# A change to a kernel

A Trainium2 kernel in raw Bass. Each change is traced through the code before it is run; then its result is given, and at the end why.

## The inputs

From the reference program:

~~~python
D_MODEL = 1024
BATCH = 1
SEQ = 512
DEPTH = 2
DEC_BATCH = 1
DEC_SEQ = 32
PAST_LEN = 256
CHUNK = 64
HEAD_DIM = 64
H_A = 8
H_B = 4
H_C = 16
D_A = H_A * HEAD_DIM
D_B = H_B * 2 * HEAD_DIM
D_C = H_C * HEAD_DIM
IN_AB = 3 * D_A + 3 * D_B
IN_C = 3 * D_C + H_C
A_LEFT_CHUNKS = 8
A_PAST = A_LEFT_CHUNKS * CHUNK
A_BAND = A_PAST + CHUNK
REL_CLIP = 128
D_FF = 2816
N_SUB = 3
MACARON_W = 0.5
Q_BLOCK = 128
EPS = 1e-6
NEG_INF = -1e30
FORGET_BIAS_INIT = 3.0
ATTN_SCALE = HEAD_DIM ** -0.5
kernel_name = 'hybrid_chunk_stream_encoder_step'
_drawn_inputs = setup_inputs
def setup_inputs(seed: int = 0) -> dict:
    key = jax.random.key(seed)
    ks = jax.random.split(key, 32)
    n_even = (DEPTH + 1) // 2
    n_odd = DEPTH // 2
    a_win = min(A_PAST, PAST_LEN)
    def nrm(k, shape, s):
        return jax.random.normal(k, shape, jnp.float32) * s
    return {
        'x_prompt': nrm(ks[0], (BATCH, SEQ, D_MODEL), 1.0),
        'x_sample': nrm(ks[1], (DEC_BATCH, DEC_SEQ, D_MODEL), 1.0),
        'c_prompt': nrm(ks[2], (BATCH, D_MODEL), 1.0),
        'c_sample': nrm(ks[3], (DEC_BATCH, D_MODEL), 1.0),
        'cache_a_k': nrm(ks[4], (n_even, DEC_BATCH, a_win, H_A, HEAD_DIM), 1.0),
        'cache_a_v': nrm(ks[5], (n_even, DEC_BATCH, a_win, H_A, HEAD_DIM), 1.0),
        'cache_b_k': nrm(ks[6], (n_even, DEC_BATCH, PAST_LEN, H_B, 2 * HEAD_DIM), 1.0),
        'cache_b_v': nrm(ks[7], (n_even, DEC_BATCH, PAST_LEN, H_B, 2 * HEAD_DIM), 1.0),
        'cache_c_k': nrm(ks[8], (n_odd, DEC_BATCH, PAST_LEN, H_C, HEAD_DIM), 1.0),
        'cache_c_v': nrm(ks[9], (n_odd, DEC_BATCH, PAST_LEN, H_C, HEAD_DIM), 1.0),
        'cache_c_logf': jax.nn.log_sigmoid(FORGET_BIAS_INIT + nrm(ks[10], (n_odd, DEC_BATCH, PAST_LEN, H_C), 1.0)),
        'w_ada': nrm(ks[11], (DEPTH, D_MODEL, 3 * N_SUB * D_MODEL), 0.1 * D_MODEL ** -0.5),
        'b_ada': nrm(ks[12], (DEPTH, 3 * N_SUB * D_MODEL), 0.02),
        'norm_pre': 1.0 + nrm(ks[13], (DEPTH, N_SUB, D_MODEL), 0.05),
        'norm_post': 1.0 + nrm(ks[14], (DEPTH, N_SUB, D_MODEL), 0.05),
        'ffn_w_gate': nrm(ks[15], (DEPTH, 2, D_MODEL, D_FF), D_MODEL ** -0.5),
        'ffn_w_up': nrm(ks[16], (DEPTH, 2, D_MODEL, D_FF), D_MODEL ** -0.5),
        'ffn_w_down': nrm(ks[17], (DEPTH, 2, D_FF, D_MODEL), D_FF ** -0.5),
        'w_in_ab': nrm(ks[18], (n_even, D_MODEL, IN_AB), D_MODEL ** -0.5),
        'w_out_ab': nrm(ks[19], (n_even, D_A + D_B, D_MODEL), (D_A + D_B) ** -0.5),
        'relpos_a': nrm(ks[20], (n_even, H_A, 2 * REL_CLIP + 1), 0.2),
        'lambda_b': nrm(ks[21], (n_even, 4, HEAD_DIM), 0.1),
        'subln_b': 1.0 + nrm(ks[22], (n_even, 2 * HEAD_DIM), 0.05),
        'w_in_c': nrm(ks[23], (n_odd, D_MODEL, IN_C), D_MODEL ** -0.5),
        'b_f': FORGET_BIAS_INIT + nrm(ks[24], (n_odd, H_C), 0.5),
        'w_out_c': nrm(ks[25], (n_odd, D_C, D_MODEL), D_C ** -0.5),
    }
def setup_inputs(seed=0):
    import zlib
    import numpy as np
    out = dict(_drawn_inputs(seed))
    spreads = {}
    factors = {'relpos_a': 2.927}
    for name, (base, spread) in spreads.items():
        noise = np.random.default_rng([zlib.crc32(name.encode()), seed]).standard_normal(out[name].shape)
        drawn = base * np.exp(spread * noise) if base else spread * noise
        out[name] = __import__('jax').numpy.asarray(drawn.astype(out[name].dtype))
    for name, factor in factors.items():
        out[name] = (out[name] * factor).astype(out[name].dtype)
    return out
~~~

## The kernel

This version passes the check below. Parts that the changes do not touch are left out, as marked.

~~~python
from contextlib import ExitStack
import numpy as np
import concourse.bass as bass
from concourse import mybir
F32 = mybir.dt.float32
F32R = mybir.dt.float32r
I32 = mybir.dt.int32
ALU = mybir.AluOpType
ACT = mybir.ActivationFunctionType
AX = mybir.AxisListType
P = 128
DM = 1024
KT = DM // P
SEQ, DEC, PAST = 512, 32, 256
TOK = SEQ + DEC
HALF = TOK // 2
# ... lines 17 to 19 left out
QT = SEQ // P
D_FF = 2816
FT = D_FF // P
HD = 64
REL = 128
NSUB = 6
# ... lines 26 to 28 left out
PSLOTS = 4
NRAW, NREG = 4, 3
KIND = ["ffn", "ab", "ffn", "ffn", "c", "ffn"]
JOB = 512
JOB_U = 4
JB = JOB // P
# ... lines 35 to 39 left out
HEAD = 3
# ... lines 41 to 44 left out
DCH = ((0, 8), (8, 7), (15, 7))
# ... lines 46 to 52 left out
SCORE_STEPS = {0: 2, 2: 2, 4: 4, 8: 2}
TURN_STEPS = {"a": (4, 8, 12), "c": (4, 8, 12), "b": (5, 9, 13), None: (4, 8, 12)}
# ... lines 55 to 66 stand in the diff
    for first, n in jobs.items():
        if first <= step < first + JOB_U:
            return n, step - first
# ... lines 70 to 72 left out
class Plan:
    def __init__(self):
        self.units = {}
# ... lines 76 to 78 left out
        self.hl_last = {}
        self.splits = 0
        self.steps = 0
        self.regular = 0
        self.done = 0
        self.count = {}
    def load(self, name, tiles, split=True, hl=None, behind=None):
# ... lines 86 to 106 stand in the diff
            self.count[name, a] = self.done
    def after(self, name):
        return self.count[name, 1]
def head_order(kind, j):
    if kind == "ffn":
# ... lines 112 to 121 left out
def head_slots(j):
# ... lines 123 to 127 left out
    last = [("d", j - 1, 7, c) for c in range(3)]
# ... lines 129 to 134 left out
def plan():
# ... lines 136 to 140 left out
    for j, kind in enumerate(KIND):
        apart = head_slots(j)
        if kind == "ffn":
            seq = [(x, j, f) for f in range(FT) for x in "gu"]
            steps = {}
            for f, n in GU_JOBS[j].items():
                for q in range(JOB_U):
# ... lines 148 to 154 stand in the diff
                hl = ("l", c - 1) if m == 6 and c > 0 else None
                s.load(("d", j, m, c), DCH[c][1], hl=hl)
                piece(DN_JOBS[j], i)
            for a in (0, 1):
# ... lines 159 to 164 stand in the diff
            if kind == "c":
                s.load(("f", j), KT, hl=("f", 0))
            for st in range(8):
                for k in range(3):
                    hl, behind = apart.get(("q", j, st, k), (None, None))
# ... lines 170 to 182 left out
def program(nc, ins, outs):
# ... lines 184 to 187 left out
    ws = plan()
    U = ws.units
# ... lines 190 to 217 left out
    with ExitStack() as ctx:
        def sem(name):
            return ctx.enter_context(nc.semaphore(name))
        cursor = [((nc.sbuf_base + 63) // 64) * 64]
        def sb_at(name, shape, dt, offset):
            return nc.alloc_sbuf_tensor_at(name, shape, dt, offset=offset)
        def size(shape):
            return int(np.prod(shape[1:])) * 4
# ... lines 226 to 229 left out
        raw = sb("raw", [P, NRAW, KT, P])
# ... lines 231 to 234 left out
        h_hi = sb("h_hi", [P, KT, TOK], F32R)
        lo_at = cursor[0]
        h_lo = sb("h_lo", [P, KT, TOK], F32R)
# ... lines 238 to 240 left out
        work = sb("work", [P, 2, TOK])
        inv_wide = sb_at("inv_wide", [P, 2, P], F32, work_at)
        sums_at = cursor[0]
        sums = sb("sums", [P, 2, 3, HALF])
# ... lines 245 to 247 left out
        acc = sb("acc", [P, 2, JOB])
# ... lines 249 to 275 left out
        union = cursor[0]
        act_hi = sb("act_hi", [P, FT, TOK], F32R)
        act_lo = sb("act_lo", [P, FT, TOK], F32R)
        end = cursor[0]
        assert end <= nc.sbuf_usable_end, (end, nc.sbuf_usable_end)
        slot_hi = {("r", i): w_hi[:, i] for i in range(NREG)}
        slot_lo = {("r", i): w_lo[:, i] for i in range(NREG)}
        def slots(kind, n, at, cols=P):
            for i in range(n):
                hl = sb_at(f"{kind}_slot{i}", [P, 2, KT, cols], F32R, at + i * size([1, 2, KT, cols]))
                slot_hi[kind, i], slot_lo[kind, i] = hl[:, 0], hl[:, 1]
            return at + n * size([1, 2, KT, cols])
# ... lines 288 to 293 stand in the diff
        for i in range(4):
# ... lines 295 to 300 stand in the diff
            return s if len(s.shape) == 4 else s[:, 0:tiles, :]
# ... lines 302 to 307 stand in the diff
        norm_rows = sb_at("norm_rows", [96, P], F32, rows_at + 512)
        ada_rows = sb_at("ada_rows", [72, 2, P], F32, rows_at + 1024)
        lam_in = sb_at("lam_in", [P, 4, HD], F32, rows_at + 2048)
        rel_in = sb_at("rel_in", [8, 257], F32, rows_at + 3072)
        rel_rev = sb_at("rel_rev", [8, 384], F32, rows_at + 3072 + 1056)
# ... lines 313 to 355 left out
        ps_s = ctx.enter_context(nc.psum_tensor("ps_s", [P, 2, 512], F32))
# ... lines 357 to 360 left out
        def bank(b):
            return lin[:, b, 0:HALF]
        def half(a):
            return slice(a * HALF, (a + 1) * HALF)
# ... lines 365 to 386 left out
        unit_done = sem("unit_done")
        hi_done = sem("hi_done")
        hi_half = sem("hi_half")
        lo_done = sem("lo_done")
# ... lines 391 to 405 left out
        gate_read = sem("gate_read")
        prod_done = sem("prod_done")
        act_hi_done = sem("act_hi_done")
        act_lo_done = sem("act_lo_done")
# ... lines 410 to 423 left out
        x_done_p = sem("x_done_p")
        x_done_v = sem("x_done_v")
# ... lines 426 to 431 stand in the diff
        job_coef = sem("job_coef")
# ... lines 433 to 522 left out
        def stages(emit, kind, after_first=None):
# ... lines 524 to 616 left out
        def gu_items():
            return [(f, (a,)) for a in (0, 1) for f in range(HEAD)] + [(f, (0, 1)) for f in range(HEAD, FT)]
        items_gu = gu_items()
        def item_banks(i):
            f, halves = items_gu[i]
# ... lines 622 to 627 stand in the diff
            f, halves = items_gu[i]
            return pair(int(up)) if len(halves) == 2 else bank(2 * int(up) + i % 2)
        def hidden_work(i):
            f, halves = items_gu[i]
            return two(work[:, f % 2, :]) if len(halves) == 2 else work[:, f % 2, half(halves[0])]
        @block.sync
        def _(sp):
            def slot_free(u):
                if u["prev"] is None:
                    return
                prev = U[u["prev"]]
# ... lines 639 to 645 stand in the diff
                turn[0] += 1
                slot_free(u)
                sp.dma_start(raw[:, u["slot"], 0:u["tiles"], 0:cols], src).then_inc(raw_in[u["slot"]], 16)
            def load_ada():
                while turn[0] < len(ws.order) and ws.order[turn[0]][0] == "ada":
# ... lines 651 to 654 left out
                    sp.dma_start(raw[:, u["slot"], 0:KT, :].rearrange("p (k a) n -> p k (a n)", k=2),
                                 job_d(name[1], name[2])).then_inc(raw_in[u["slot"]], 16)
            turn = [0]
            sp.dma_start(c_rows[0:8, :], c_prompt.rearrange("g (k p) -> (g k) p", p=P)).then_inc(const_in, 16)
            sp.dma_start(c_rows[8:16, :], c_sample.rearrange("g (k p) -> (g k) p", p=P)).then_inc(const_in, 16)
# ... lines 660 to 662 left out
            for l in range(2):
                sp.dma_start(ada_rows[:, l, :], b_ada[l].rearrange("(f p) -> f p", p=P)).then_inc(const_in, 16)
# ... lines 665 to 674 left out
            for j, kind in enumerate(KIND):
                if kind == "ffn":
# ... lines 677 to 686 left out
                    for m, c in down_units():
                        k0, tiles = DCH[c]
                        load(("d", j, m, c), down_d[j][m, :, k0:k0 + tiles, :])
                        load_ada()
                else:
                    if kind == "c":
                        load(("f", j), wfl_d, 16)
                    for st in range(8):
                        t = st // 2 if kind == "ab" else st
                        first = 12 * (st % 2) + t if kind == "ab" else t
# ... lines 697 to 724 left out
        def _(pool):
# ... lines 726 to 812 left out
            def kv(st):
                if st.st < 8:
# ... lines 815 to 819 left out
                    if n == "c":
# ... lines 821 to 824 left out
                        if st.st == 0:
                            for c, landed in ((slice(0, SEQ), dk_in[0]), (slice(SEQ, SEQ + PAST + DEC), dk_rest)):
                                for hh in range(2):
                                    pool.dma_start(dk_b[:, 0, hh, c],
                                                   dec_rows[hh][:, c].broadcast_to([P, c.stop - c.start]))\
                                        .then_inc(landed, 16)
# ... lines 831 to 834 left out
                    pool.wait_ge(tr_out, st.at("tr") + (counts[st.kind][st.st + 1]["tr"] - counts[st.kind][st.st]["tr"]))
                    settle(pool)
# ... lines 837 to 847 stand in the diff
                        last_end(j)
                    continue
                pool.wait_ge(unit_done, ws.after(("d", j - 1, 7, 2)))
# ... lines 851 to 862 left out
        def _(pe):
            steps = [0]
            def out_part(j, m, k):
                u = U["o", j, m]
                if k == 0:
                    pe.wait_ge(lo_done, u["idx"] + 1)
                w_h, w_l = slot_hi[u["hl"]], slot_lo[u["hl"]]
# ... lines 870 to 877 left out
            def chunk(name, halves, out, hi, lo, k0=0, first=True, last=True, gradual=None, mid=None):
# ... lines 879 to 881 left out
                w_h, w_l = slot_hi[u["hl"]], slot_lo[u["hl"]]
                for k in range(u["tiles"]):
# ... lines 884 to 891 left out
                                                 stop=last and k == u["tiles"] - 1 and n == 2)
# ... lines 893 to 895 left out
            def pair_chunk(names, a, outs, gradual, mid):
                units = [U[name] for name in names]
# ... lines 898 to 1006 left out
            def head_bank(j, kind, a, i, name):
                if kind == "ffn":
                    item = HEAD * a + i // 2
                    up = name[0] == "u"
                    base = ITEMS * ffn_index(j)
# ... lines 1012 to 1033 left out
            def head(j, kind):
                names = head_order(kind, j)
                for a in (0, 1):
# ... lines 1037 to 1039 left out
                    for i, name in enumerate(names):
                        if i >= 2:
# ... lines 1042 to 1052 stand in the diff
                        if not up and f in sums_at:
                            turn_job(sums_at[f], j)
            def project(j, kind):
                base = ITEMS * ffn_index(j)
                sums_behind = {f + 4: n for f, n in DN_JOBS[j].items()} if kind == "ffn" else {}
                groups_of = out_order(kind, j)
                for part, group in enumerate(groups_of):
                    for i, (name, halves) in enumerate(group):
# ... lines 1061 to 1065 left out
                        for a in halves:
                            if c == 0:
                                if m >= 2:
                                    pe.wait_ge(sq_done, last_before(j, m - 2, a) + 1)
# ... lines 1070 to 1080 stand in the diff
                                mid[2] = {3 if kind == "ffn" else 2: lambda: spread(j, 0, 2)}
                            else:
                                mid[4] = {0: turn_first}
                            mid = mid.get(i)
                        chunk(name, halves, out, *src, k0=DCH[c][0] if kind == "ffn" else 0, first=c == 0,
                              last=kind != "ffn" or c == len(DCH) - 1, mid=mid)
# ... lines 1087 to 1093 left out
            nc.tensor.transpose(ps_s[:, 0, 16:112], norm_rows[:], ident[0:96, 0:96]).then_inc(const_tr, 1)
            nc.tensor.transpose(ps_s[:, 1, 0:72], ada_rows[:, 0, :], ident[0:72, 0:72])
            nc.tensor.transpose(ps_s[:, 1, 72:144], ada_rows[:, 1, :], ident[0:72, 0:72]).then_inc(const_tr, 1)
# ... lines 1097 to 1351 left out
            last = NSUB - 1
            for n, (src, a, t) in enumerate(nat_turns):
                if n == 0:
                    pe.wait_ge(y_done, last_before(last, 6, 1) + 1)
                elif n == 1:
                    pe.wait_ge(y_norm_v, y_norms(last, 0, KT - 1)[1])
# ... lines 1358 to 1363 left out
                if n == 3:
                    pe.wait_ge(y_done, last_before(last, 7, 1) + 1)
# ... lines 1366 to 1370 left out
        def _(act):
            def split(name):
                u = U[name]
                act.wait_ge(raw_in[u["slot"]], u["landed"])
                if u["hl_prev"] is not None:
# ... lines 1376 to 1383 stand in the diff
                    if u["hl_prev"] is not None:
                        act.wait_ge(unit_done, ws.after(u["hl_prev"]))
                t = slice(4 * part, 4 * part + 4)
                nc.scalar.activation(slot_hi[u["hl"]][:, t, :], raw[:, u["slot"], t, :], ACT.Copy)\
                    .then_inc(hi_done if part else hi_half, 1)
            def take(j, m, a):
                n = last_before(j, m, a)
                i = n - 2 * KT * j
# ... lines 1392 to 1401 stand in the diff
                        act.wait_ge(mean_done, 2 + 2 * j + b + 1)
                    elif q > 0:
                        act.wait_ge(sq_added, adds(j, b, q))
                    dst = square_slot(i)
# ... lines 1406 to 1411 left out
                for g, c, h in cols:
                    k = nc.scalar.activation(y[:, m, c], src[:, h], ACT.Identity,
                                             scale=co_gate[:, j % 2, m, g:g + 1], bias=zero[:, 0:1])
# ... lines 1415 to 1429 left out
            def hidden(j, a, tiles):
                for m in tiles:
                    act.wait_ge(pre_done, 2 * KT * j + KT * a + m + 1)
                    act.wait_ge(job_coef, JOB_POS[6 * j + m // JB] + 1)
# ... lines 1434 to 1437 left out
            def gate(j, i):
                base = ITEMS * ffn_index(j)
                f, halves = items_gu[i]
                act.wait_ge(unit_done, ws.count[("g", j, f), halves[-1]])
                if i >= 2:
                    act.wait_ge(act_lo_done, base + i - 1)
                elif j > 0:
                    act.wait_ge(mean_done, 2 + 2 * j)
                nc.scalar.activation(hidden_work(i), gate_out(i, False), ACT.Silu).then_inc(gate_read, 1)
            def act_part(j, i):
                base = ITEMS * ffn_index(j)
                f, halves = items_gu[i]
                act.wait_ge(prod_done, base + i + 1)
                if j == 0 and f == 8:
# ... lines 1452 to 1457 stand in the diff
                a, t = nat_last[n]
                r = rows(t)
                act.wait_ge(nat_ps, len(nat_first) + turn_of("x", n) + 1)
                nc.scalar.activation(x_nat[0:r, t, a * 512:a * 512 + 512], turn_to(turn_of("x", n))[0:r, :], ACT.Copy)\
                    .then_inc(nat_a, 1)
            def tail_ffn(j):
                take(j, 6, 0)
                if j + 1 == NSUB:
# ... lines 1466 to 1469 left out
                    act.wait_ge(unit_done, ws.count[("d", j, 7, 1), 1])
# ... lines 1471 to 1552 left out
            def head_ffn(j):
# ... lines 1554 to 1567 left out
                for i in range(HEAD, 2 * HEAD):
# ... lines 1569 to 1572 left out
                    if i == HEAD + 2:
                        split(("u", j, HEAD))
                    act_part(j, i)
            def gate_up(j):
# ... lines 1577 to 1586 stand in the diff
                act.wait_ge(pv_done, off["c"]["pv"] + (40 if kind == "c" else 0))
                load_table(2 * j + 1, ACT.Sqrt)
# ... lines 1589 to 1594 left out
            def project_ffn(j):
                names = [("d", j, m, c) for m, c in down_units()]
                load_table(2 * j + 1, ACT.Sqrt)
# ... lines 1598 to 1603 stand in the diff
                tail_ffn(j)
            act.wait_ge(const_tr, 1)
            nc.scalar.activation(silu_c[:].rearrange("p k g -> p g k"),
                                 ps_s[:, 0, 0:16].rearrange("p (g k) -> p g k", g=2), ACT.Silu).then_inc(silu_c_done, 1)
# ... lines 1608 to 1610 left out
            nc.scalar.activation(silu_first[:, 0:2], ps_s[:, 0, 0:16:KT], ACT.Silu).then_inc(silu_c_done, 1)
            act.wait_ge(pool_const, 9)
            for m in range(KT):
                if m in X_ACT:
                    act.wait_ge(xt_ps, m + 1)
                    nc.scalar.activation(x[:, m, :], turned_x0(m), ACT.Copy).then_inc(x_copied_a, 1)
# ... lines 1617 to 1770 left out
            def normed_hi(hd, src, src_dec):
# ... lines 1772 to 1774 left out
                nc.scalar.activation(o_hi[:, 4 + hd, SEQ:TOK], src_dec, ACT.Copy).then_inc(o_hi_done, 1)
            def empty_forget():
                for n, (dst, k) in enumerate(((lf_nat, 0), (dqT, 1))):
                    act.wait_ge(fl_ps, 2 + n)
                    nc.scalar.activation(dst[:, 0:QT, :], ps_s[:, k, 0:64].rearrange("p (t h) -> p t h", h=16),
                                         ACT.Copy).then_inc(fl_act, 1)
                    nc.scalar.activation(dst[0:DEC, QT, :], ps_s[0:DEC, k, 64:80], ACT.Copy).then_inc(fl_act, 1)
# ... lines 1782 to 1792 left out
        def _(dve):
            def split(name):
# ... lines 1795 to 1802 stand in the diff
                    dve.wait_ge(hi_done, u["idx"] + 1)
                else:
# ... lines 1805 to 1807 left out
                i = nc.vector.tensor_tensor(slot_lo[u["hl"]][:, t, :], raw[:, u["slot"], t, :],
                                            slot_hi[u["hl"]][:, t, :].bitcast(F32), ALU.subtract)
                if part:
                    i.then_inc(lo_done, 1)
            coef_n = [0]
            def step(ins):
                ins.then_inc(coef, 1)
                coef_n[0] += 1
                dve.wait_ge(coef, coef_n[0])
            def accumulate(n, k):
                u = U["ada", n, k]
                nth = JOB_POS[n] - len(START)
                if k == 0 and nth > 0:
                    dve.wait_ge(job_summed, JOB_POS[n])
                dve.wait_ge(raw_in[u["slot"]], u["landed"])
# ... lines 1823 to 1838 left out
            def coefs(n):
                j, kind, tiles = coef_of(n)
# ... lines 1841 to 2058 left out
            def head_ffn(j):
# ... lines 2060 to 2095 left out
                split(("u", j, HEAD))
            def gate_up(j):
                head_ffn(j)
# ... lines 2099 to 2114 stand in the diff
            def project_ffn(j):
                names = [("d", j, m, c) for m, c in down_units()]
                held = None
# ... lines 2118 to 2123 stand in the diff
                        held = None
                    p = piece_at(DN_JOBS[j], i)
                    if p is not None:
# ... lines 2127 to 2401 left out
def kernel(**inputs):
# ... lines 2403 to 2406 left out
    for name in _INS:
        a = np.ascontiguousarray(inputs[name])
        arrays[f"in_{name}"] = a
        ins.append(nc.dram_tensor(f"in_{name}", a.shape, mybir.dt.from_np(a.dtype), kind="ExternalInput").ap())
# ... lines 2411 to 2414 left out
~~~

## The check

Each version is built for the chip and then run in the instruction-level simulator with its race detector on. The run must end, and the outputs must be finite and agree with the reference within bounds. A version can fail by a data race, a semaphore race, a deadlock, NaN or inf, wrong values, a read of memory that it has not written, or a refusal by the build. The simulator fills memory that was never written with NaN and refuses most reads of bytes that still belong to an earlier tile.

## Change 1, to the kernel above

~~~diff
--- before.py
+++ after.py
@@ -55,12 +55,21 @@
 GU_JOBS = {0: {f: 4 + i for i, f in enumerate((4, 6, 8, 10, 12, 14, 16, 18))},
            2: {f: 16 + i for i, f in enumerate((4, 7, 10, 13, 16, 19))},
            3: {f: 25 + i for i, f in enumerate((4, 7, 10, 13, 16, 19))},
-           5: {4: 34, 8: 35}}
+           5: {3: 34}}
 DN_JOBS = {0: {4 * i: 12 + i for i in range(4)}, 2: {5 * i: 22 + i for i in range(3)},
-           3: {5 * i: 31 + i for i in range(3)}, 5: {}}
+           3: {5 * i: 31 + i for i in range(3)}, 5: {4: 35}}
+SEVEN = {5: range(6, FT)}
+LATE = (range(12, 17), range(17, FT), ())
+PARTS = ("P1", "P5", "P6", "P3", "P7", "P2", "P4")
 JOB_ORDER = list(START) + list(range(4, NJOB))
 JOB_POS = {n: i for i, n in enumerate(JOB_ORDER)}
 ITEMS = 2 * HEAD + FT - HEAD
+def by_seven(j, f):
+    return f in SEVEN.get(j, ())
+def first_seven(j):
+    return SEVEN[j][0] if j in SEVEN else None
+def pair_number(j, f):
+    return sum(len(r) for q, r in SEVEN.items() if q < j) + f - SEVEN[j][0]
 def ffn_index(j):
     return KIND[:j].count("ffn")
 def piece_at(jobs, step):
@@ -86,21 +95,34 @@
         slot = len(self.order) % NRAW
         self.raw_used[slot] += 1
         u = dict(name=name, tiles=tiles, slot=slot, landed=16 * self.raw_used[slot], prev=self.raw_last[slot],
-                 idx=None, hl=None, hl_prev=None, behind=behind, acc=None)
+                 idx=None, hl=None, hl_prev=None, behind=behind, acc=None, free=None)
         self.raw_last[slot] = name
-        if split:
-            u["idx"] = self.splits
-            self.splits += 1
+        if split is None:
+            pass
+        elif split:
             if hl is None:
                 hl = ("r", self.regular % NREG)
                 self.regular += 1
-            u["hl"], u["hl_prev"] = hl, self.hl_last.get(hl)
-            self.hl_last[hl] = name
+            self.give(u, hl)
+            u["free"] = u["idx"]
         else:
             self.steps += 4
             u["acc"] = self.steps
         self.units[name] = u
         self.order.append(name)
+    def give(self, u, hl):
+        u["idx"] = self.splits
+        self.splits += 1
+        u["hl"], u["hl_prev"] = hl, self.hl_last.get(hl)
+        self.hl_last[hl] = u["name"]
+    def sums(self, j, f, v, a, b):
+        g, u = self.units["g", j, f], self.units["u", j, f]
+        for key, raw, hl in (("V", u, v), ("A", u, a), ("B", g, b)):
+            w = dict(name=(key, j, f), slot=raw["slot"], landed=raw["landed"], behind=None, acc=None,
+                     tiles=KT // 2 if key == "V" else KT)
+            self.give(w, hl)
+            self.units[key, j, f] = w
+            raw["free"] = w["idx"]
     def step(self, name, halves):
         self.done += 1
         for a in halves:
@@ -148,7 +170,21 @@
                     steps[2 * f + 1 + q] = (n, q)
             for i, name in enumerate(seq):
                 hl, behind = apart.get(name, (None, None))
-                s.load(name, KT, hl=hl, behind=behind)
+                x, _, f = name
+                if by_seven(j, f):
+                    n = f - SEVEN[j][0]
+                    if n == 0 and x == "g":
+                        spare, a, b = (("r", (s.regular + k) % NREG) for k in range(3))
+                        s.hl_last["b", 0] = ("u", j, f - 1)
+                        other = ("b", 0)
+                    if x == "g":
+                        s.load(name, KT, hl=spare)
+                    else:
+                        s.load(name, KT, split=None)
+                        s.sums(j, f, ("v", n % 2), a, b)
+                        a, b, spare, other = b, a, other, spare
+                else:
+                    s.load(name, KT, hl=hl, behind=behind)
                 if i in steps:
                     s.load(("ada",) + steps[i], KT, split=False)
             for i, (m, c) in enumerate(down_units()):
@@ -159,6 +195,12 @@
                 for name in head_order(kind, j):
                     s.step(name, (a,))
             for f in range(HEAD, FT):
+                if by_seven(j, f):
+                    for part in PARTS:
+                        s.step((part, j, f), (0, 1))
+                    for name, part in (("g", "P2"), ("A", "P7"), ("B", "P3"), ("V", "P4")):
+                        s.count[(name, j, f), 1] = s.count[(part, j, f), 1]
+                    continue
                 for x in "gu":
                     s.step((x, j, f), (0, 1))
         else:
@@ -288,6 +330,10 @@
         assert slots("l", 2, lo_at) <= lo_at + size([1, KT, TOK])
         assert slots("x", 3, union + size([1, FT + 10, TOK])) <= end
         slots("e", 3, union + 2 * size([1, KT, TOK]))
+        for i in range(2):
+            hl = sb_at(f"v_slot{i}", [P, 2, KT // 2, P], F32R, sums_at + i * size([1, 2, KT // 2, P]))
+            slot_hi["v", i], slot_lo["v", i] = hl[:, 0], hl[:, 1]
+        assert 2 * size([1, 2, KT // 2, P]) <= size([1, 2, 3, HALF]) + size([1, TOK])
         slot_hi["f", 0], slot_lo["f", 0] = f_hl[:, 0], f_hl[:, 1]
         def first_half(a, f):
             return a[:, f:f + 4, 0:2 * P].rearrange("p f (h n) -> p f h n", h=2)
@@ -295,6 +341,8 @@
             slot_hi["s", i], slot_lo["s", i] = first_half(act_hi, 3 + 4 * i), first_half(act_lo, 3 + 4 * i)
         for i in range(2):
             slot_hi["m", i], slot_lo["m", i] = first_half(act_hi, 8 * i), first_half(act_hi, 8 * i + 4)
+        slot_hi["b", 0], slot_lo["b", 0] = (
+            h[:, 0:4, HALF:HALF + 2 * P].rearrange("p f (h n) -> p f h n", h=2) for h in (h_hi, h_lo))
         def w_tile(s, k):
             return s[:, k // 2, k % 2, :] if len(s.shape) == 4 else s[:, k, :]
         def w_all(s, tiles):
@@ -302,6 +350,14 @@
         def raw_all(u, s):
             r = raw[:, u["slot"], 0:u["tiles"], 0:s.shape[-1]]
             return r.rearrange("p (f h) n -> p f h n", h=2) if len(s.shape) == 4 else r
+        act_f = sb_at("act_f", [P, FT, TOK], F32, union + size([1, FT, TOK]))
+        t_at = union + size([1, 6, TOK])
+        t_hi, t_lo, t_f = {}, {}, {}
+        for k in range(4):
+            at = t_at + k * size([1, 4, TOK])
+            t_hi[k + 1] = sb_at(f"t_hi{k}", [P, 4, HALF], F32R, at)
+            t_lo[k + 1] = sb_at(f"t_lo{k}", [P, 4, HALF], F32R, at + size([1, 2, TOK]))
+            t_f[k + 1] = sb_at(f"t_f{k}", [P, 4, HALF], F32, at + size([1, 2, TOK]))
         x_nat = sb_at("x_nat", [P, QT + 1, DM], F32, union)
         rows_at = union + size([1, QT + 1, DM])
         c_rows = sb_at("c_rows", [16, P], F32, rows_at)
@@ -426,6 +482,14 @@
         pre_done = sem("pre_done")
         h_hi_done = sem("h_hi_done")
         h_lo_done = sem("h_lo_done")
+        t_step = sem("t_step")
+        t_hi_done = sem("t_hi_done")
+        t_lo_done = sem("t_lo_done")
+        w_summed = sem("w_summed")
+        part_copied = sem("part_copied")
+        gate_summed = sem("gate_summed")
+        late_silu = sem("late_silu")
+        up_summed = sem("up_summed")
         acc_step = sem("acc_step")
         acc_folded = sem("acc_folded")
         job_summed = sem("job_summed")
@@ -622,6 +686,17 @@
             if len(halves) == 2:
                 return (0, 1), (2, 3)
             return (i % 2,) * 2, (2 + i % 2,) * 2
+        T_ORDER = (3, 1, 2, 4)
+        def seven_banks(n):
+            if n % 2 == 0:
+                return bank(0), bank(1), ps_s[:, 0, 0:HALF]
+            return bank(2), bank(3), ps_s[:, 1, 0:HALF]
+        def kept(k):
+            return work[:, k // 2, half(k % 2)]
+        def item_of(f):
+            return HEAD + f
+        def t_of(f):
+            return {0: "P5", 1: "P6", 2: "P7", 3: "P4"}[(f - 6) // 4]
         def columns(halves):
             return slice(halves[0] * HALF, (halves[-1] + 1) * HALF)
         def gate_out(i, up):
@@ -639,7 +714,7 @@
                 if prev["acc"] is not None:
                     sp.wait_ge(acc_step, prev["acc"])
                 else:
-                    sp.wait_ge(lo_done, prev["idx"] + 1)
+                    sp.wait_ge(lo_done, prev["free"] + 1)
             def load(name, src, cols=P):
                 u = U[name]
                 assert ws.order[turn[0]] == name, (ws.order[turn[0]], name)
@@ -837,11 +912,39 @@
                     for src, (dp, ds) in zip((k_nat, v_nat), kv_out[n]):
                         pool.dma_start(dp[st.tile_of(0)], src[:, st.new, 0:QT, :]).then_inc(kv_stored[st.new], 16)
                         pool.dma_start(ds[st.tile_of(0)], src[0:DEC, st.new, QT, :]).then_inc(kv_stored[st.new], 16)
+            t_n = [0]
+            def block_sums(j):
+                pool.wait_ge(h_lo_done, 2 * KT * (j + 1))
+                first, second = slice(0, 4), slice(4, 8)
+                def add(out, left, right, op):
+                    nc.gpsimd.tensor_tensor(out, left, right, op).then_inc(t_step, 1)
+                    t_n[0] += 1
+                    pool.wait_ge(t_step, t_n[0])
+                def part(h, tiles, a):
+                    return h[:, tiles, half(a)].bitcast(F32)
+                for k, tiles in ((3, second), (1, first)):
+                    b = 1
+                    minus = (first, 1) if k == 3 else (first, 0)
+                    add(t_f[k][:], part(h_hi, tiles, b), part(h_hi, *minus), ALU.subtract)
+                    add(t_f[k][:], t_f[k][:], part(h_lo, tiles, b), ALU.add)
+                    add(t_f[k][:], t_f[k][:], part(h_lo, *minus), ALU.subtract)
+                add(t_f[2][:], t_f[3][:], part(h_hi, first, 0), ALU.add)
+                add(t_f[2][:], t_f[2][:], part(h_lo, first, 0), ALU.add)
+                add(t_f[4][:], t_f[2][:], part(h_hi, second, 0), ALU.subtract)
+                add(t_f[4][:], t_f[4][:], part(h_lo, second, 0), ALU.subtract)
+            def up_sums(j):
+                for f in SEVEN[j]:
+                    n = pair_number(j, f)
+                    pool.wait_ge(part_copied, 4 * n + 4)
+                    nc.gpsimd.tensor_tensor(kept(3), kept(3), kept(2), ALU.add).then_inc(up_summed, 1)
             dec_rows = dec_scratch.rearrange("h (o n) -> h o n", o=1)
             pool.wait_ge(rel_done, 2)
             pool.dma_start(rel_rows[:, :], rel_rev[:]).then_inc(rel_dram, 16)
             for j, kind in enumerate(KIND):
                 if kind == "ffn":
+                    if j in SEVEN:
+                        block_sums(j)
+                        up_sums(j)
                     if j + 1 < NSUB:
                         ffn_end(j)
                     else:
@@ -1042,11 +1145,47 @@
                             out = {a: head_bank(j, kind, a, i, name)}
                             chunk(name, (a,), out, h_hi, h_lo,
                                   mid={3: lambda: spread(j - 1, 1, 2)} if a == 0 and i == 2 else None)
+            def part_product(name, unit, kh, out, moving, begins, ready=None):
+                u = U[unit]
+                pe.wait_ge(lo_done, u["idx"] + 1)
+                if ready is not None:
+                    pe.wait_ge(*ready)
+                w_h, w_l = slot_hi[u["hl"]], slot_lo[u["hl"]]
+                hi, lo = moving
+                for k in range(4):
+                    for n, (w, mv) in enumerate(((w_h, hi), (w_h, lo), (w_l, hi))):
+                        m = nc.tensor.matmul(out, w_tile(w, 4 * kh + k), mv[:, k, :], start=begins and k == 0 and n == 0,
+                                             stop=k == 3 and n == 2, skip_group_check=not begins)
+                m.then_inc(unit_done, 1)
+                steps[0] += 1
+                assert ws.count[name, 1] == steps[0], (name, steps[0])
+            def seven_products(j, f, i):
+                n, base = pair_number(j, f), ITEMS * ffn_index(j)
+                x_bank, z_bank, w_bank = seven_banks(n)
+                def of_h(tiles, a):
+                    return h_hi[:, tiles, half(a)], h_lo[:, tiles, half(a)]
+                def of_t(k):
+                    return t_hi[k], t_lo[k]
+                first, second = slice(0, 4), slice(4, 8)
+                if f == SEVEN[j][0]:
+                    pe.wait_ge(t_lo_done, 4 * (n // len(SEVEN[j]) + 1))
+                    pe.wait_ge(gate_read, base + i)
+                pe.wait_ge(prod_done, base + i - 1)
+                part_product(("P1", j, f), ("g", j, f), 0, x_bank, of_h(first, 0), True)
+                part_product(("P5", j, f), ("A", j, f), 1, z_bank, of_t(1), True)
+                part_product(("P6", j, f), ("B", j, f), 0, x_bank, of_t(2), False, (part_copied, 4 * n + 1))
+                part_product(("P3", j, f), ("B", j, f), 1, z_bank, of_h(second, 1), False, (part_copied, 4 * n + 2))
+                part_product(("P7", j, f), ("A", j, f), 0, x_bank, of_t(3), False, (part_copied, 4 * n + 3))
+                part_product(("P2", j, f), ("g", j, f), 1, w_bank, of_h(second, 0), True)
+                part_product(("P4", j, f), ("V", j, f), 0, x_bank, of_t(4), False, (part_copied, 4 * n + 4))
             def gate_up(j):
                 base = ITEMS * ffn_index(j)
                 sums_at = {f + 2: n for f, n in GU_JOBS[j].items()}
                 for i in range(2 * HEAD, ITEMS):
                     f = items_gu[i][0]
+                    if by_seven(j, f):
+                        seven_products(j, f, i)
+                        continue
                     for up, name in enumerate((("g", j, f), ("u", j, f))):
                         pe.wait_ge(prod_done if up else gate_read, base + i)
                         chunk(name, (0, 1), {a: lin[:, item_banks(i)[up][a], 0:HALF] for a in (0, 1)}, h_hi, h_lo)
@@ -1070,11 +1209,16 @@
                                     pe.wait_ge(y_done, last_before(j, m - 2, a) + 1)
                                 elif kind == "ffn":
                                     pe.wait_ge(prod_done if m else gate_read, base + ITEMS)
-                        if kind == "ffn" and m == 0:
+                                    if j in SEVEN:
+                                        pe.wait_ge(prod_done, base + ITEMS - 1)
+                        if kind == "ffn" and m == 0 and j not in SEVEN:
                             pe.wait_ge(act_lo_done, base + HEAD + sum(DCH[c]))
                         out = {a: bank(2 * (m % 2) + a) for a in halves}
                         src = (act_hi, act_lo) if kind == "ffn" else (o_hi, o_lo)
                         mid = None
+                        if kind == "ffn" and m == 0 and j in SEVEN:
+                            mid = {k: lambda at=base + item_of(DCH[c][0] + k) + 1: pe.wait_ge(act_lo_done, at)
+                                   for k in range(DCH[c][1])}
                         if part == 2:
                             mid = {1: {3: lambda: spread(j, 0, 1)}}
                             if j + 1 < NSUB:
@@ -1376,8 +1520,11 @@
                     act.wait_ge(unit_done, ws.after(u["hl_prev"]))
                 if u["behind"] is not None:
                     act.wait_ge(unit_done, ws.count[u["behind"]])
+                if name[0] in "AB":
+                    act.wait_ge(w_summed, 4 * pair_number(*name[1:]) + (2 if name[0] == "A" else 4))
                 dst = slot_hi[u["hl"]]
-                nc.scalar.activation(w_all(dst, u["tiles"]), raw_all(u, dst), ACT.Copy).then_inc(hi_done, 1)
+                src = raw[:, u["slot"], 4:8, :] if name[0] == "V" else raw_all(u, dst)
+                nc.scalar.activation(w_all(dst, u["tiles"]), src, ACT.Copy).then_inc(hi_done, 1)
             def half_split(u, part):
                 if part == 0:
                     act.wait_ge(raw_in[u["slot"]], u["landed"])
@@ -1392,10 +1539,11 @@
                 act.wait_ge(unit_done, ws.count[item_unit(j, m), a])
                 src = bank(2 * (m % 2) + a)
                 gated = j + 1 < NSUB
+                if m % JB == 0:
+                    act.wait_ge(job_coef, JOB_POS[6 * j + 4 + m // JB] + 1)
                 if m == 0:
                     act.wait_ge(mean_done, 2 + 2 * j)
                     dst = sums[:, a, 0:2, :]
-                    act.wait_ge(job_coef, JOB_POS[6 * j + 5] + 1)
                 else:
                     q, b = slot_before(j, a, m)
                     if q in APART[KIND[j]]:
@@ -1452,6 +1600,55 @@
                     act.wait_ge(rel_dram, 32)
                 nc.scalar.activation(act_hi[:, f, columns(halves)], work[:, f % 2, columns(halves)], ACT.Copy)\
                     .then_inc(act_hi_done, 1)
+            def block_highs(j, ks):
+                n = len([q for q in SEVEN if q < j])
+                for k in ks:
+                    act.wait_ge(t_step, 10 * n + {3: 7, 1: 6, 2: 9, 4: 10}[k])
+                    nc.scalar.activation(t_hi[k][:], t_f[k][:], ACT.Copy, scale=-1.0 if k < 3 else 1.0)\
+                        .then_inc(t_hi_done, 1)
+            def late_high(j, f):
+                act.wait_ge(prod_done, ITEMS * ffn_index(j) + item_of(f) + 1)
+                act.wait_ge(unit_done, ws.count[(t_of(f), j, FT - 1), 1])
+                nc.scalar.activation(act_hi[:, f, :], act_f[:, f, :], ACT.Copy).then_inc(act_hi_done, 1)
+            def seven_item(j, f, i):
+                n, base = pair_number(j, f), ITEMS * ffn_index(j)
+                x_bank, z_bank, _ = seven_banks(n)
+                first, last = f == SEVEN[j][0], f == FT - 1
+                def keep(part, src, dst):
+                    act.wait_ge(unit_done, ws.count[(part, j, f), 1])
+                    nc.scalar.activation(kept(dst), src, ACT.Copy).then_inc(part_copied, 1)
+                if first:
+                    act.wait_ge(act_lo_done, base + i - 1)
+                else:
+                    act.wait_ge(prod_done, base + i)
+                keep("P1", x_bank, 0)
+                if first:
+                    split(("g", j, f + 1))
+                if last:
+                    split(("d", j, 0, 0))
+                else:
+                    split(("V", j, f + 1))
+                if first:
+                    act.wait_ge(act_lo_done, base + i)
+                keep("P5", z_bank, 3)
+                keep("P6", x_bank, 1)
+                if last:
+                    for q in range(6, 9):
+                        late_high(j, q)
+                else:
+                    split(("A", j, f + 1))
+                act.wait_ge(gate_summed, 2 * n + 1)
+                nc.scalar.activation(kept(1), kept(1), ACT.Silu).then_inc(late_silu, 1)
+                keep("P7", x_bank, 2)
+                if last:
+                    for q in range(9, 12):
+                        late_high(j, q)
+                else:
+                    split(("B", j, f + 1))
+                act.wait_ge(gate_summed, 2 * n + 2)
+                nc.scalar.activation(kept(0), kept(0), ACT.Silu).then_inc(gate_read, 1)
+                if f + 2 < FT:
+                    split(("g", j, f + 2))
             def load_table(n, func):
                 nc.scalar.activation(warm[:, n:n + 1], eps[:, 0:1], func)
             def turned_x(n):
@@ -1577,10 +1774,21 @@
                 head_ffn(j)
                 for i in range(2 * HEAD, ITEMS):
                     f = items_gu[i][0]
+                    if by_seven(j, f):
+                        seven_item(j, f, i)
+                        continue
                     if f > HEAD:
                         split(("u", j, f))
                     gate(j, i)
-                    split(("g", j, f + 1) if f + 1 < FT else ("d", j, 0, 0))
+                    if f + 2 == first_seven(j):
+                        block_highs(j, T_ORDER[0:2])
+                    if f + 1 == first_seven(j):
+                        block_highs(j, T_ORDER[2:4])
+                        for key in "gVA":
+                            split((key, j, f + 1))
+                        split(("B", j, f + 1))
+                    else:
+                        split(("g", j, f + 1) if f + 1 < FT else ("d", j, 0, 0))
                     act_part(j, i)
             def project_mixer(j, kind):
                 act.wait_ge(s_ps, off["c"]["s"] * (1 if kind == "ab" else 2))
@@ -1598,6 +1806,9 @@
                 for i, (m, c) in enumerate(down_units()):
                     if i + 1 < len(names):
                         split(names[i + 1])
+                    if j in SEVEN and m == 0:
+                        for f in LATE[c]:
+                            late_high(j, f)
                     if c == 2 and m < 6:
                         take(j, m, 0)
                         take(j, m, 1)
@@ -1795,8 +2006,63 @@
                 u = U[name]
                 dve.wait_ge(hi_done, u["idx"] + 1)
                 w_h, w_l = slot_hi[u["hl"]], slot_lo[u["hl"]]
-                nc.vector.tensor_tensor(w_all(w_l, u["tiles"]), raw_all(u, w_l),
+                src = raw[:, u["slot"], 4:8, :] if name[0] == "V" else raw_all(u, w_l)
+                nc.vector.tensor_tensor(w_all(w_l, u["tiles"]), src,
                                         w_all(w_h, u["tiles"]).bitcast(F32), ALU.subtract).then_inc(lo_done, 1)
+            def weight_sums(j, f):
+                g, u = (raw[:, U[x, j, f]["slot"], :, :] for x in "gu")
+                g1, g2, u1, u2 = g[:, 0:4, :], g[:, 4:8, :], u[:, 0:4, :], u[:, 4:8, :]
+                done = 4 * pair_number(j, f)
+                dve.wait_ge(lo_done, U["V", j, f]["idx"] + 1)
+                nc.vector.tensor_tensor(u2, u1, u2, ALU.add).then_inc(w_summed, 1)
+                dve.wait_ge(w_summed, done + 1)
+                nc.vector.tensor_tensor(u1, g1, u1, ALU.add).then_inc(w_summed, 1)
+                dve.wait_ge(w_summed, done + 2)
+                nc.vector.tensor_tensor(g1, u2, g1, ALU.add).then_inc(w_summed, 1)
+                dve.wait_ge(w_summed, done + 3)
+                nc.vector.tensor_tensor(g2, g1, g2, ALU.add).then_inc(w_summed, 1)
+            def block_lows(j, ks):
+                n = len([q for q in SEVEN if q < j])
+                for k in ks:
+                    dve.wait_ge(t_hi_done, 4 * n + T_ORDER.index(k) + 1)
+                    nc.vector.scalar_tensor_tensor(t_lo[k][:], t_f[k][:], -1.0 if k < 3 else 1.0, t_hi[k][:].bitcast(F32),
+                                                   ALU.mult, ALU.subtract).then_inc(t_lo_done, 1)
+            def late_low(j, f):
+                dve.wait_ge(act_hi_done, ITEMS * ffn_index(j) + item_of(f) + 1)
+                nc.vector.tensor_tensor(act_lo[:, f, :], act_f[:, f, :], act_hi[:, f, :].bitcast(F32), ALU.subtract)\
+                    .then_inc(act_lo_done, 1)
+            def seven_item(j, f, i):
+                n, base = pair_number(j, f), ITEMS * ffn_index(j)
+                x_bank, z_bank, w_bank = seven_banks(n)
+                last = f == FT - 1
+                if not last:
+                    split(("g", j, f + 1))
+                    split(("V", j, f + 1))
+                    weight_sums(j, f + 1)
+                else:
+                    split(("d", j, 0, 0))
+                dve.wait_ge(unit_done, ws.count[("P3", j, f), 1])
+                dve.wait_ge(part_copied, 4 * n + 3)
+                nc.vector.tensor_tensor(kept(1), kept(1), z_bank, ALU.add).then_inc(gate_summed, 1)
+                if last:
+                    for q in range(6, 9):
+                        late_low(j, q)
+                else:
+                    split(("A", j, f + 1))
+                dve.wait_ge(unit_done, ws.count[("P2", j, f), 1])
+                nc.vector.tensor_tensor(kept(0), kept(0), w_bank, ALU.add).then_inc(gate_summed, 1)
+                dve.wait_ge(late_silu, n + 1)
+                dve.wait_ge(up_summed, n + 1)
+                nc.vector.scalar_tensor_tensor(act_f[:, f, half(1)], kept(1), -1.0, kept(3), ALU.mult, ALU.mult)
+                if last:
+                    for q in range(9, 12):
+                        late_low(j, q)
+                else:
+                    split(("B", j, f + 1))
+                dve.wait_ge(gate_read, base + i + 1)
+                dve.wait_ge(unit_done, ws.count[("P4", j, f), 1])
+                nc.vector.scalar_tensor_tensor(act_f[:, f, half(0)], kept(0), -1.0, x_bank, ALU.mult, ALU.mult)\
+                    .then_inc(prod_done, 1)
             halves_split = [0]
             def half_split(u, part):
                 if part:
@@ -2099,16 +2365,30 @@
                 jobs = {2 * f: n for f, n in GU_JOBS[j].items()}
                 for i in range(2 * HEAD, ITEMS):
                     f = items_gu[i][0]
+                    if by_seven(j, f):
+                        seven_item(j, f, i)
+                        continue
                     if f > HEAD:
                         split(("u", j, f))
                     p = piece_at(jobs, 2 * f)
                     if p is not None:
                         accumulate(*p)
-                    split(("g", j, f + 1) if f + 1 < FT else ("d", j, 0, 0))
+                    if f + 2 == first_seven(j):
+                        block_lows(j, T_ORDER[0:2])
+                    if f + 1 == first_seven(j):
+                        block_lows(j, T_ORDER[2:4])
+                        split(("g", j, f + 1))
+                        split(("V", j, f + 1))
+                        weight_sums(j, f + 1)
+                        split(("A", j, f + 1))
+                    else:
+                        split(("g", j, f + 1) if f + 1 < FT else ("d", j, 0, 0))
                     p = piece_at(jobs, 2 * f + 1)
                     if p is not None:
                         accumulate(*p)
                     product(j, i)
+                    if f + 1 == first_seven(j):
+                        split(("B", j, f + 1))
                     act_low(j, i)
                     if f - 2 in GU_JOBS[j]:
                         coefs(GU_JOBS[j][f - 2])
@@ -2118,6 +2398,9 @@
                 for i, (m, c) in enumerate(down_units()):
                     if i + 1 < len(names):
                         split(names[i + 1])
+                    if j in SEVEN and m == 0:
+                        for f in LATE[c]:
+                            late_low(j, f)
                     if held is not None:
                         add_squares(j, held, 0)
                         add_squares(j, held, 1)
~~~

### Trace

1. Hunks in order.
- Tables: job 34 moves to f=3 of sub-layer 5, and job 35 to its down phase at unit 4. `SEVEN={5: range(6,22)}`, `LATE` and `PARTS` are new.
- Plan: `split=None`, `give`, `sums` (units V, A, B), a `free` index, step counts for seven parts.
- Buffers: `v` slots over `sums`, `b` slot in `h_hi`/`h_lo`, `act_f` over `act_lo`, `t_*` over `act_hi`.
- Eight semaphores; bank helpers over `lin` and `ps_s`; raw-slot release by `free`.
- Pool: `block_sums`, `up_sums`. PE: `seven_products`, new waits for the down product. Act and DVE: seven-item code, late high/low splits, a moved `job_coef` wait.

2. Is the algebra right? Let A=[g1 g2; -u1 -u2] and B be the h blocks. `weight_sums` gives u2←u1+u2=-S1, u1←g1+u1=S3, g1←-S2, g2←S4. Pool gives T3=B22-B12, T1=B12-B11, T2=T3+B11, T4=T2-B21; T1 and T2 are negated by `-1.0 if k < 3`. So P5=S1T1, P6=S2T2, P3=S4B22, P7=S3T3, and V·T4=u2·T4=-A22·T4. x_bank ends as P1+P6+P7-A22T4, which is minus up for half 0. kept(1)=P1+P6+(P5+P3) is gate half 1; kept(3)=P5+(P1+P6+P7) is minus up half 1; kept(0)=P1+P2 is gate half 0. Both products carry `-1.0`, so the signs close.

3. Block sums in time. `t_step` goes 3 for T3, 6 for T1, 8 for T2, 10 for T4. `block_highs` waits `{3:7, 1:6, 2:9, 4:10}`. T3 is last read by add 7 and T2 by add 9, so `t_lo`, in place over `t_f`, is written after the last Pool read (Act waits, then `t_hi_done` passes it to DVE). Each Pool add waits on its own semaphore, which the Trainium skill asks for where cores could differ.

4. Overlay. `t_at` is act tile 6; k=1..4 take tiles 6-9, 10-13, 14-17, 18-21. `t_of` maps those to P5, P6, P7, P4, the last reads of t1, t2, t3, t4. `late_high` waits for that part of f=21 before overwriting. Items 6, 7 and 8 write tiles 3-5 only. Do head weights live under `t_f`? Slots `x` start at tile FT+10, outside `act_hi`; slots `e` and `s` do overlap it. `head_slots` is left out, so which of them sub-layer 5 uses is not shown, and Pool waits only for `h_lo_done` 96. This remains open.

5. `b` slot: tiles 0-3, columns 272 to 528 of `h_hi`/`h_lo`, block B12. `of_h` reads only (first,0), (second,0), (second,1). Its first writer is the split of g7, after P1(6); `hl_last["b",0]` is ("u",5,5), and P1(6) follows `t_lo_done` 4, hence all Pool reads. Closed.

6. Weight slots, with R0 for spare. n=0: g6 R0, A6 R1, B6 R2. n=1: g7 b, A7 R2, B7 R1. n=2: g8 R0, A8 R1, B8 R2. A7 waits for B6's P3, B7 for A6's P7, g8 for g6's P2. Act issues those splits after copying P6, after copying P7, and at the item's end; P3 needs only copy 2, P7 copy 3, P2 nothing further, so none waits on itself. At n=15 g21 is in b, B21 in R1, A21 in R2; d00 takes R0 behind g20, and the next two wait for P3 and P7 of f=21. Closed.

7. Split order must match idx. Plan: g6 V6 A6 B6 g7 V7 A7 B7. Act: the four at f=5, then g7 V7 A7 B7 g8, then V8 and so on. DVE: g6 V6 A6, B6 after `product`, then g7 V7 A7 B7. `lo_done` and `hi_done` agree. V is read from raw before u2 is overwritten: `dve.wait_ge(lo_done, U["V", j, f]["idx"] + 1)`, whose low follows the Act high. A's high waits for sum 2, B's for sum 4. Raw u is freed at A and raw g at B, through `free`; g8 then reuses a slot freed in item 6 or earlier.

8. At f=5 Act stands in B6's split waiting for u5, before `act_part(8)`. u5 needs its low split and `prod_done` base+8, both already issued on DVE. DVE does `product(8)` before B6 and `act_low` after, so there is no cycle.

9. PSUM. n=0 uses banks 0 and 1 after `gate_read` base+9; n=1 uses 2 and 3 after `prod_done` base+9, which covers item 8's up banks; n=2 returns to 0 and 1 after base+10, item 9. P6, P3, P7, P4 use start False after `part_copied` 4n+1 to 4n+4, so each Act copy precedes the next write to that bank. By the Trainium skill's PSUM page such adds land on set bits, and a synchronised read of a partial sum in mid-group is allowed. DVE reads z after P3 and w after P2; both next change two items later behind `prod_done`. Does `turn_job(34)` at f=5 share `ps_s` with P2(6)? Its target is left out, so this is not decided.

10. `work`. kept(0) at f=6 waits `act_lo_done` base+8 (item 7 used half 0 of `work`), kept(3) base+9. Later items wait `prod_done` base+i. Pool adds kept(2) into kept(3) after copy 4n+4; DVE waits `up_summed` n+1 and `late_silu` n+1. Every in-place edit has its wait.

11. `v` slots: 2×4096=8192 bytes against 6528 of `sums` plus 2176 of the next tensor. 1664 bytes spill past `sums`; what lies there is left out, though the assert sizes it as a [1,TOK] buffer. `sums` itself is rewritten in `take` after d(0,2), later on PE than P4(21).

12. Last item and down phase. Act: d00, P1, P5, P6 copies, highs 6-8, silu, P7 copy, highs 9-11, silu. DVE: gate sum, lows 6-8, second gate sum, product half 1, lows 9-11, product half 0. Each wait meets an earlier issue. `LATE[0]` makes 12-16 and `LATE[1]` 17-21, in order; d(0,1) needs up to 14 and d(0,2) up to 21. PE waits `act_lo_done` base+f+4 per tile through `mid`; item_of(f)=f+3 matches the list of 25 items. The hook's place inside `chunk` is left out; the eight hidden lines before the matmul's end fit a call ahead of it. Bank 0/1 waits base+24 (f=20), banks 2/3 base+25 (f=21).

13. Jobs. Loads of 34 stand after u3, g4, u4, g5; DVE accumulates at steps 6 to 9 in the same order; PE turns at f=5, coefs follow at f=5. Job 35 accumulates at down units 4-7 and is turned at 8. `take` now waits 34 at m=0 and 35 at m=4, the coefficients it reads. Are the `unit_done` counts right? PE's part order equals `PARTS`, one step each, so the asserts hold.

14. Operands: Pool touches only SBUF; each DVE operation has at most one PSUM input; matmul operands are F32R tiles written as such.

15. No fault is established. The riskiest access is the late overwrite of `act_hi` and `act_lo`, closed by `t_of`, `act_hi_done` and the per-tile `act_lo_done` waits. Left open are the head slots under `t_f`, the tensor behind `sums` and the job's PSUM bank; a fault there could be a data race. The forecast is a pass.

Verdict before the run: it passes the check (chance of passing: 73 in 100).

### Result

The version passed the check. It also gave the right result on a Trainium2 chip.

## Why change 1 passed

A near version read memory that it had not written, or went out of bounds:

~~~text
RuntimeError: Attempt to read data for sbuf tensor t_f2_110 (id: 67) accessed memory that's potentially conflicting with
  - t_lo2_109 (line 263, 
~~~

From that version to this one:

~~~diff
--- before.py
+++ after.py
@@ -67,4 +67,6 @@
 def by_seven(j, f):
     return f in SEVEN.get(j, ())
+def first_seven(j):
+    return SEVEN[j][0] if j in SEVEN else None
 def pair_number(j, f):
     return sum(len(r) for q, r in SEVEN.items() if q < j) + f - SEVEN[j][0]
@@ -1779,7 +1781,7 @@
                         split(("u", j, f))
                     gate(j, i)
-                    if by_seven(j, f + 2):
+                    if f + 2 == first_seven(j):
                         block_highs(j, T_ORDER[0:2])
-                    if by_seven(j, f + 1):
+                    if f + 1 == first_seven(j):
                         block_highs(j, T_ORDER[2:4])
                         for key in "gVA":
@@ -2372,7 +2374,7 @@
                     if p is not None:
                         accumulate(*p)
-                    if by_seven(j, f + 2):
+                    if f + 2 == first_seven(j):
                         block_lows(j, T_ORDER[0:2])
-                    if by_seven(j, f + 1):
+                    if f + 1 == first_seven(j):
                         block_lows(j, T_ORDER[2:4])
                         split(("g", j, f + 1))
@@ -2386,5 +2388,5 @@
                         accumulate(*p)
                     product(j, i)
-                    if by_seven(j, f + 1):
+                    if f + 1 == first_seven(j):
                         split(("B", j, f + 1))
                     act_low(j, i)
~~~

The easiest place to break is the in-place pair: `t_f[k]` and `t_lo[k]` lie at the same address, `at + size([1, 2, TOK])`. Once `block_lows` has run for k, the low part stands where the float block was, so each `block_highs` and `block_lows` must run exactly once per k.

The guards `f + 2 == first_seven(j)` and `f + 1 == first_seven(j)` ensure this. For sub-layer 5 the first value is 6, so blocks 3 and 1 are handled at f=4 and blocks 2 and 4 at f=5. Before that, `t_step` values 7, 6, 9 and 10 hold the split behind Pool's last read of each block.

The near version tested `by_seven(j, f + 2)`. At f=5 that asks whether 7 lies in `range(6, FT)`, which is true, so blocks 3 and 1 were processed again. `t_f2` and `t_lo2` are the tensors of k=3, first in `T_ORDER`. The message's read of `t_f2` against `t_lo2` is that second pass, the only thing the differing lines change, either in Act's copy or in DVE's subtraction; the printed message does not name the engine. The rule comes from the code's overlay and the message: in the simulator most reads of a name are refused after another name has written its bytes, unless the first name has written them again since.

The trace in hindsight. The forecast was right. One detail is false: step 12 lists d00 before the P1 copy on Act, while the code runs `keep("P1", x_bank, 0)` first and then `split(("d", j, 0, 0))`; the verdict does not rest on it. Step 3 came nearest to the deciding place: it noted that `t_lo` lies in place over `t_f` and recounted the `t_step` waits correctly. It never counted how many times `block_highs` and `block_lows` run, which is what the near version broke. The pass settles, in the simulator, the doubts of step 4 (head slots under `t_f`), step 9 (the PSUM target of `turn_job`) and step 11 (the buffer behind `sums`). Those three steps, and the hook's place inside `chunk` in step 12, rested on left-out lines.

To carry over. Where a change puts a result over its own input under another name, run the loop guard by hand for each trip near the boundary and check that the in-place step fires once; a range test on `f + 2` can hold on more than one trip.
